# Opening FFN of layer 0: split-precision norm sums, a side PSUM tile for the second gate unit, and earlier weight splitting

A Trainium2 kernel in raw Bass, reviewed for correctness before it was run.

## The reference

~~~python
import math
import jax, jax.numpy as jnp
from jax import lax
import numpy as np
D_MODEL = 1024
BATCH = 1
SEQ = 512
DEPTH = 2
HEAD_DIM = 64
A_GROUPS = ((128, 1), (512, 4), (2048, 16))
A_HEADS_PER_GROUP = 4
A_N_GROUPS = len(A_GROUPS)
A_WIDTH = A_N_GROUPS * A_HEADS_PER_GROUP * HEAD_DIM
A_OUT = A_HEADS_PER_GROUP * HEAD_DIM
BLK = 128
B_CHUNK = 128
B_GROUPS = 4
B_WIDTH = 512
B_GROUP_DIM = B_WIDTH // B_GROUPS
C_WINDOWS = (2, 4, 8, 16)
C_GROUPS = len(C_WINDOWS)
C_WIDTH = 512
C_GROUP_DIM = C_WIDTH // C_GROUPS
N_BRANCH = 3
D_FF = 2816
EPS = 1e-6
Q_OFF = 0
K_OFF = Q_OFF + A_WIDTH
V_OFF = K_OFF + A_WIDTH
UB_OFF = V_OFF + A_WIDTH
VB_OFF = UB_OFF + B_WIDTH
C_OFF = VB_OFF + B_WIDTH
G_OFF = C_OFF + C_WIDTH
IN_WIDTH = G_OFF + N_BRANCH * D_MODEL
kernel_name = "hybrid_dilated_gmlp_pool_macaron"
def rms_norm(x, g):
    xf = x.astype(jnp.float32)
    y = xf * lax.rsqrt(jnp.mean(xf * xf, axis=-1, keepdims=True) + EPS)
    return (y * g.astype(jnp.float32)).astype(x.dtype)
def layer_norm(x, g, b):
    xf = x.astype(jnp.float32)
    mu = jnp.mean(xf, axis=-1, keepdims=True)
    xc = xf - mu
    y = xc * lax.rsqrt(jnp.mean(xc * xc, axis=-1, keepdims=True) + EPS)
    return (y * g.astype(jnp.float32) + b.astype(jnp.float32)).astype(x.dtype)
def swiglu(h, w_gate, w_up, w_down):
    return (jax.nn.silu(h @ w_gate) * (h @ w_up)) @ w_down
def dilated_window_attention(q, k, v, window, dil):
    Bn, S, H, Dh = q.shape
    span = window // dil
    unit = dil * BLK
    S_pad = -(-S // unit) * unit
    L = S_pad // dil
    nb = L // BLK
    def to_strided(t):
        t = jnp.pad(t, ((0, 0), (0, S_pad - S), (0, 0), (0, 0)))
        t = t.reshape(Bn, L, dil, H, Dh).transpose(0, 2, 3, 1, 4)
        return t.reshape(Bn, dil, H, nb, BLK, Dh)
    qs, ks, vs = to_strided(q), to_strided(k), to_strided(v)
    prev = lambda t: jnp.pad(t, ((0, 0), (0, 0), (0, 0), (1, 0), (0, 0), (0, 0)))[:, :, :, :-1]
    kb = jnp.concatenate([prev(ks), ks], axis=4)
    vb = jnp.concatenate([prev(vs), vs], axis=4)
    qi = jnp.arange(BLK)[:, None] + BLK
    kj = jnp.arange(2 * BLK)[None, :]
    dist = qi - kj
    band = (dist >= 0) & (dist <= span)
    blk = jnp.arange(nb)[:, None, None]
    valid = band[None] & ~((blk == 0) & (kj[None] < BLK))
    scale = 1.0 / math.sqrt(Dh)
    s = jnp.einsum('brhnqc,brhnkc->brhnqk', qs, kb,
                   preferred_element_type=jnp.float32) * scale
    s = jnp.where(valid, s, -1e30)
    m = jnp.max(s, axis=-1, keepdims=True)
    p = jnp.exp(s - m)
    l = jnp.sum(p, axis=-1, keepdims=True)
    o = jnp.einsum('brhnqk,brhnkc->brhnqc', p, vb.astype(jnp.float32)) / l
    lse = (m + jnp.log(l))[..., 0]
    o = o.reshape(Bn, dil, H, L, Dh).transpose(0, 3, 1, 2, 4).reshape(Bn, S_pad, H, Dh)[:, :S]
    lse = lse.reshape(Bn, dil, H, L).transpose(0, 3, 1, 2).reshape(Bn, S_pad, H)[:, :S]
    return o, lse
def dilated_attention_mixture(q, k, v):
    outs, lses = [], []
    for g, (window, dil) in enumerate(A_GROUPS):
        o, lse = dilated_window_attention(q[:, :, g], k[:, :, g], v[:, :, g], window, dil)
        outs.append(o)
        lses.append(lse)
    w = jax.nn.softmax(jnp.stack(lses, axis=0), axis=0)
    o = jnp.sum(w[..., None] * jnp.stack(outs, axis=0), axis=0)
    Bn, S = o.shape[:2]
    return o.reshape(Bn, S, A_OUT).astype(q.dtype)
def spatial_gating(u, v, w_s, b_s, ln_g, ln_b):
    v = layer_norm(v, ln_g, ln_b)
    Bn, S, _ = v.shape
    nc = S // B_CHUNK
    vc = v.reshape(Bn, nc, B_CHUNK, B_GROUPS, B_GROUP_DIM)
    causal = jnp.tril(jnp.ones((B_CHUNK, B_CHUNK), dtype=bool))
    w = jnp.where(causal[None], w_s, 0.0).astype(v.dtype)
    mixed = jnp.einsum('gts,bnsgc->bntgc', w, vc) + b_s.T[None, None, :, :, None]
    return u * mixed.reshape(Bn, S, B_WIDTH)
def multiscale_pool(xc, w_c, scale_c):
    Bn, S, _ = xc.shape
    xg = xc.reshape(Bn, S, C_GROUPS, C_GROUP_DIM).astype(jnp.float32)
    cs = jnp.cumsum(xg, axis=1)
    t1 = jnp.arange(1, S + 1, dtype=jnp.float32)
    pooled = []
    for gi, w in enumerate(C_WINDOWS):
        c = cs[:, :, gi]
        shifted = jnp.pad(c, ((0, 0), (w, 0), (0, 0)))[:, :S]
        cnt = jnp.minimum(t1, float(w))[None, :, None]
        pooled.append((c - shifted) / cnt - xg[:, :, gi])
    pooled = jnp.stack(pooled, axis=2)
    y = jnp.einsum('bsgc,gcd->bsgd', pooled, w_c.astype(jnp.float32)) * scale_c.astype(jnp.float32)
    return y.reshape(Bn, S, C_WIDTH).astype(xc.dtype)
def setup_inputs(seed: int = 0) -> dict:
    key = jax.random.key(seed)
    ks = jax.random.split(key, 32)
    f32 = jnp.float32
    nrm = lambda k, shape, fan_in: jax.random.normal(k, shape, f32) * (fan_in ** -0.5)
    gain = lambda k, shape: 1.0 + 0.05 * jax.random.normal(k, shape, f32)
    small = lambda k, shape: 0.01 * jax.random.normal(k, shape, f32)
    L = DEPTH
    return {
        "x": jax.random.normal(ks[0], (BATCH, SEQ, D_MODEL), f32),
        "ffn1_norm": gain(ks[1], (L, D_MODEL)),
        "ffn1_w_gate": nrm(ks[2], (L, D_MODEL, D_FF), D_MODEL),
        "ffn1_w_up": nrm(ks[3], (L, D_MODEL, D_FF), D_MODEL),
        "ffn1_w_down": nrm(ks[4], (L, D_FF, D_MODEL), D_FF),
        "mix_norm": gain(ks[5], (L, D_MODEL)),
        "w_in": nrm(ks[6], (L, D_MODEL, IN_WIDTH), D_MODEL),
        "b_gate": small(ks[7], (L, N_BRANCH * D_MODEL)),
        "b_ln_g": gain(ks[8], (L, B_WIDTH)),
        "b_ln_b": small(ks[9], (L, B_WIDTH)),
        "b_w_s": nrm(ks[10], (L, B_GROUPS, B_CHUNK, B_CHUNK), B_CHUNK),
        "b_b_s": gain(ks[11], (L, B_GROUPS, B_CHUNK)),
        "c_w": nrm(ks[12], (L, C_GROUPS, C_GROUP_DIM, C_GROUP_DIM), C_GROUP_DIM),
        "c_scale": gain(ks[13], (L, C_GROUPS, C_GROUP_DIM)),
        "w_proj_a": nrm(ks[14], (L, A_OUT, D_MODEL), A_OUT),
        "w_proj_b": nrm(ks[15], (L, B_WIDTH, D_MODEL), B_WIDTH),
        "w_proj_c": nrm(ks[16], (L, C_WIDTH, D_MODEL), C_WIDTH),
        "w_out": nrm(ks[17], (L, D_MODEL, D_MODEL), D_MODEL),
        "ffn2_norm": gain(ks[18], (L, D_MODEL)),
        "ffn2_w_gate": nrm(ks[19], (L, D_MODEL, D_FF), D_MODEL),
        "ffn2_w_up": nrm(ks[20], (L, D_MODEL, D_FF), D_MODEL),
        "ffn2_w_down": nrm(ks[21], (L, D_FF, D_MODEL), D_FF),
        "final_norm": gain(ks[22], (D_MODEL,)),
    }
def reference(x, ffn1_norm, ffn1_w_gate, ffn1_w_up, ffn1_w_down, mix_norm, w_in, b_gate,
              b_ln_g, b_ln_b, b_w_s, b_b_s, c_w, c_scale, w_proj_a, w_proj_b, w_proj_c,
              w_out, ffn2_norm, ffn2_w_gate, ffn2_w_up, ffn2_w_down, final_norm):
    Bn, S, D = x.shape
    for i in range(DEPTH):
        x = x + 0.5 * swiglu(rms_norm(x, ffn1_norm[i]), ffn1_w_gate[i], ffn1_w_up[i], ffn1_w_down[i])
        h = rms_norm(x, mix_norm[i])
        z = h @ w_in[i]
        qkv_shape = (Bn, S, A_N_GROUPS, A_HEADS_PER_GROUP, HEAD_DIM)
        q = z[..., Q_OFF:K_OFF].reshape(qkv_shape)
        k = z[..., K_OFF:V_OFF].reshape(qkv_shape)
        v = z[..., V_OFF:UB_OFF].reshape(qkv_shape)
        y_a = dilated_attention_mixture(q, k, v)
        uv = jax.nn.gelu(z[..., UB_OFF:C_OFF], approximate=False)
        y_b = spatial_gating(uv[..., :B_WIDTH], uv[..., B_WIDTH:], b_w_s[i], b_b_s[i],
                             b_ln_g[i], b_ln_b[i])
        y_c = multiscale_pool(z[..., C_OFF:G_OFF], c_w[i], c_scale[i])
        gates = jax.nn.sigmoid(z[..., G_OFF:] + b_gate[i]).reshape(Bn, S, N_BRANCH, D)
        merged = (gates[:, :, 0] * (y_a @ w_proj_a[i])
                  + gates[:, :, 1] * (y_b @ w_proj_b[i])
                  + gates[:, :, 2] * (y_c @ w_proj_c[i]))
        x = x + merged @ w_out[i]
        x = x + 0.5 * swiglu(rms_norm(x, ffn2_norm[i]), ffn2_w_gate[i], ffn2_w_up[i], ffn2_w_down[i])
    return rms_norm(x, final_norm)
_drawn_inputs = setup_inputs
def setup_inputs(seed=0):
    import zlib
    import numpy as np
    out = dict(_drawn_inputs(seed))
    spreads = {}
    factors = {'b_gate': 8.0,
     'b_ln_g': 4.196,
     'b_ln_b': 31.628,
     'b_b_s': 2.793,
     'c_scale': 2.969,
     'ffn2_norm': 3.483}
    for name, (base, spread) in spreads.items():
        noise = np.random.default_rng([zlib.crc32(name.encode()), seed]).standard_normal(out[name].shape)
        drawn = base * np.exp(spread * noise) if base else spread * noise
        out[name] = __import__('jax').numpy.asarray(drawn.astype(out[name].dtype))
    for name, factor in factors.items():
        out[name] = (out[name] * factor).astype(out[name].dtype)
    return out
~~~

## The kernel before

This version passed the check below.

Parts that the change does not touch are left out, as marked.

~~~python
from contextlib import ExitStack, contextmanager
import concourse.bass as bass
from concourse import mybir
F32 = mybir.dt.float32
F32R = mybir.dt.float32r
BF16 = mybir.dt.bfloat16
I32 = mybir.dt.int32
ALU = mybir.AluOpType
ACT = mybir.ActivationFunctionType
P = 128
EPS = 1e-6
HEAD_DIM = 64
HEADS = 4
GROUPS = 3
WINDOW0 = 128
RES = 4
CHUNK = 128
POOL_WINDOWS = (2, 4, 8, 16)
PAD = 16
MASKED = -1e30
UNIT_K = 8
UNIT_N = 256
# ... lines 23 to 46 left out
def trunk(nc, x, ffn1_norm, ffn1_w_gate, ffn1_w_up, ffn1_w_down, mix_norm, w_in, b_gate, b_ln_g,
          b_ln_b, b_w_s, b_b_s, c_w, c_scale, w_proj_a, w_proj_b, w_proj_c, w_out, ffn2_norm,
          ffn2_w_gate, ffn2_w_up, ffn2_w_down, final_norm, out):
    DEPTH, D, FF = ffn1_w_gate.shape
    S = x.shape[1]
    KD = D // P
    KF = FF // P
    FF_UNITS = FF // UNIT_N
    D_PAIRS = D // UNIT_N
    TILES = S // P
    A_OUT = HEADS * HEAD_DIM
    A_WIDTH = GROUPS * A_OUT
    BW = b_ln_g.shape[1]
    KA, KB = A_OUT // P, BW // P
    Q_OFF, K_OFF, V_OFF = 0, A_WIDTH, 2 * A_WIDTH
    UB_OFF = 3 * A_WIDTH
    VB_OFF, C_OFF, G_OFF = UB_OFF + BW, UB_OFF + 2 * BW, UB_OFF + 3 * BW
    ATT = HEADS * RES
    PAIRS = ATT // 2
    NEAR = 3 * P
    HQ = P // 2
    KEYS = NEAR + 2 * P
    QK_UNITS = ((0, 1), (2, 3), (4, 5))
    PART_PAIRS = ((0, 3), (3, 7), (7, 11))
    PART_AT = (0, 10, 22)
    DOWN_K = [(2 * p0, 2 * p1) for p0, p1 in PART_PAIRS]
    HALF = x.shape[1] // 2
    KH = KD // 2
    Q = KH * P
    T1_, T3_, T2_, T4_, B11_, B21_, B22_ = (i * Q for i in range(7))
    A11_, A12_, A22_, S1_, S2_, S3_, S4_ = range(7)
    HI_ORDER = (A11_, A12_, A22_, S1_, S3_, S2_, S4_)
    assert (S, D, TILES, RES, KD) == (4 * P, 8 * P, 4, 4, 8) and len(DOWN_K) == 3
    assert FF % UNIT_N == 0 and D_PAIRS == 4 and BW == 2 * UNIT_N == S
    with ExitStack() as ctx:
# ... lines 82 to 84 left out
        KB_ = 1024
# ... lines 86 to 103 left out
        M = 118 * KB_
# ... lines 105 to 133 left out
        UNIT = UNIT_K * UNIT_N
# ... lines 135 to 137 left out
        CP = PAD + S
# ... lines 139 to 143 left out
        V_SIDES = (1, 0, 0)
# ... lines 145 to 167 left out
        T_FINAL = DEPTH * KD
        T_MIX = T_FINAL + KD
        T_FFN2 = T_MIX + DEPTH * KD
        T_BGATE = T_FFN2 + DEPTH * KD
        T_CSCALE = T_BGATE + DEPTH * 3 * KD
        N_VEC = T_CSCALE + DEPTH * KB
        GAINS = DEPTH * KD
        assert N_VEC <= P
        psum = [ctx.enter_context(nc.psum_tensor(f"psum{s}", [P, 2 * S], F32)) for s in range(2)]
        side = [ctx.enter_context(nc.psum_tensor(f"side{s}", [P, 2 * S], F32)) for s in range(2)]
        def sem(name):
            return ctx.enter_context(nc.semaphore(name))
# ... lines 180 to 251 left out
        PHASE = 6 * 2 * 3 * KD
        SCORES_AT = (10, 48, 86, 124, 162, 194, 226, 258)
        TURNS_AT = (38, 76, 114, 152, 185, 217, 249, 281)
        MASK_STEPS = 1 + P // RES + (RES - 1) + 6 * RES
        OUT_DVE = ((0, 0, D // 2), (0, D // 2, D), (2, 0, D), (3, 0, D // 2))
        OUT_ACT = ((1, 0, D // 2), (1, D // 2, D), (3, D // 2, D))
        SUMS_AT = D - P
        OUT_BANKS = (0, 2, 0, 1)
# ... lines 260 to 388 left out
        def _(pool):
# ... lines 390 to 392 left out
            fill(ones[:, :], 1.0)
            pool.wait_ge(consts_made, 2)
            nc.gpsimd.affine_select(out=ident[:, :], in_=ident[:, :], compare_op=ALU.not_equal, fill=1.0,
                                    base=0, pattern=[[-1, P]], channel_multiplier=1).then_inc(consts_made, 1)
            fill(masks[:, :], 0.0)
            pool.wait_ge(consts_made, 4)
            nc.gpsimd.memset(masks[:, NEAR + P:KEYS], MASKED).then_inc(mask_step, 1)
            n = 1
            for d in range(0, P, RES):
                m2 = masks[:, NEAR + P:KEYS]
                pool.wait_ge(mask_step, n)
                nc.gpsimd.affine_select(out=m2, in_=m2, compare_op=ALU.not_equal, fill=0.0, base=-d,
                                        pattern=[[-1, P]], channel_multiplier=1).then_inc(mask_step, 1)
                n += 1
            pool.wait_ge(mask_step, n)
            for r in range(1, RES):
                nc.gpsimd.tensor_copy(masks[:, r * KEYS + NEAR + P:(r + 1) * KEYS], masks[:, NEAR + P:KEYS]).then_inc(mask_step, 1)
                n += 1
            for r in range(RES):
                near = masks[:, r * KEYS + P:r * KEYS + NEAR]
                for sign, base_ in ((1, r - P), (-1, P + WINDOW0 - r)):
                    nc.gpsimd.affine_select(out=near, in_=near, compare_op=ALU.is_ge, fill=MASKED, base=base_,
                                            pattern=[[-sign, 2 * P]], channel_multiplier=RES * sign).then_inc(mask_step, 1)
                    n += 1
                    pool.wait_ge(mask_step, n)
                ends = masks[:, r * KEYS:r * KEYS + P]
                for sign, base_, fill_ in ((1, r, MASKED), (-1, WINDOW0 - r, MASKED), (-1, 3 * P - 1 - r, 0.0)):
                    nc.gpsimd.affine_select(out=ends, in_=ends, compare_op=ALU.is_ge, fill=fill_, base=base_,
                                            pattern=[[-sign, P]], channel_multiplier=RES * sign).then_inc(mask_step, 1)
                    n += 1
                    pool.wait_ge(mask_step, n)
                m1 = masks[:, r * KEYS + NEAR:r * KEYS + NEAR + P]
                nc.gpsimd.affine_select(out=m1, in_=m1, compare_op=ALU.is_ge, fill=MASKED, base=0,
                                        pattern=[[-1, P]], channel_multiplier=1).then_inc(mask_step, 1)
                n += 1
            assert n == MASK_STEPS
            for layer in range(DEPTH):
                pool.wait_ge(side_evacuated[1], 4 + layer * 4 + (2 * layer + 1) * (PART_PAIRS[2][1] - PART_PAIRS[1][0]))
                nc.gpsimd.affine_select(out=w_sT[:, :], in_=w_sT[:, :], compare_op=ALU.is_ge, fill=0.0, base=0,
                                        pattern=[[0, KB], [1, CHUNK]], channel_multiplier=-1).then_inc(w_sT_made, 1)
        @block.tensor
        def _(pe):
            counts = {k: Count() for k in ("ev0", "ev1", "sv0", "sv1", "h", "acc", "act", "w_sT", "pooled",
                                           "vb", "p", "pT", "head", "y", "merged", "unit7", "s", "acc_split")}
            counts["unit"] = Count(2)
            pe_slot = [0]
            def begin(s):
                pe.wait_ge(evacuated[s], counts[f"ev{s}"].next())
                return psum[s]
            def begin_side(s):
                pe.wait_ge(side_evacuated[s], counts[f"sv{s}"].next())
                return side[s]
            def unit(third=False):
                pe.wait_ge(split_made, counts["unit"].next())
                slot = pe_slot[0]
                pe_slot[0] = 1 - slot
                return (w_hi_3, w_lo_3) if third else (w_hi[slot], w_lo[slot])
            def columns(dst, w, x_hi, x_lo, ks, first, last, x_k0=0, need=None, pause=None, halves=False):
                whi, wlo = w
                order = [(c, k) for c in range(2) for k in ks]
                if need:
                    order = [(c, k) for part in (ks[:-2], ks[-2:]) for c in range(2) for k in part]
                for at, (c, k) in enumerate(order):
                    if c == 0 and need:
                        need(k)
                    if at == 6 and pause:
                        pause()
                    a = slice(k * UNIT_N + c * P, k * UNIT_N + (c + 1) * P)
                    b = slice((x_k0 + k) * S, (x_k0 + k + 1) * S)
                    for n, (l, r) in enumerate(((whi, x_hi), (whi, x_lo), (wlo, x_hi))):
                        mm = nc.tensor.matmul(dst[:, c * S:(c + 1) * S], l[:, a], r[:, b],
                                              start=first and k == ks[0] and n == 0,
                                              stop=last and k == ks[-1] and n == 2)
                    if halves and c == 0 and k == ks[-1]:
                        mm.then_inc(last_half_done, 1)
# ... lines 468 to 470 left out
                for k in range(KD):
                    for n, (l, r) in enumerate(((whi, h_hi), (whi, h_lo), (wlo, h_hi))):
                        mm = nc.tensor.matmul(o, l[:, k * P:(k + 1) * P], r[:, k * S:(k + 1) * S],
                                              start=(k == 0 and n == 0), stop=(k == KD - 1 and n == 2))
                return mm
            def need_h(k):
                if k % 2 == 0:
                    pe.wait_ge(h_ready, counts["h"].next())
            def norm_sums(by_token):
                first = counts["acc"].now() == 0
                pe.wait_ge(acc_ready, counts["acc"].next(1 + KD))
                o = begin_side(0)
                if first:
                    mm = nc.tensor.matmul(o[:, 0:S], ones[:, :], acc[:, :], start=True, stop=True)
                else:
                    pe.wait_ge(acc_split, counts["acc_split"].next())
                    nc.tensor.matmul(o[:, 0:S], ones_r[:, :], acc_hi[:, :], start=True, stop=False)
                    mm = nc.tensor.matmul(o[:, 0:S], ones_r[:, :], acc_lo[:, :], start=False, stop=True)
                if by_token:
                    mm = token_sums(o, S)
                mm.then_inc(side_done[0], 1)
            def token_sums(o, at_col):
                for t in range(TILES):
                    mm = nc.tensor.matmul(o[:, at_col + t:at_col + t + 1], acc[:, t * P:(t + 1) * P], ones[:, 0:1],
                                          start=True, stop=True)
                return mm
            def open_ffn():
                o = begin(0)
                columns(o, unit(), h_hi, h_lo, range(KD), True, True, need=need_h).then_inc(unit_done, 1)
            def product(o, col, x, w_h, w_l):
                for k in range(KH):
# ... lines 502 to 506 left out
            def unit7(n, s0):
# ... lines 508 to 520 left out
                product(o, HALF, A12_, w(B21_), b_lo(1, 0)).then_inc(product_done, 1)
                pe.wait_ge(part_made, 3 * m + 2)
                product(o, 0, S2_, w(T2_), t_lo(T2_)).then_inc(product_done, 1)
                product(o, 2 * HALF, S3_, w(T3_), t_lo(T3_)).then_inc(product_done, 1)
                product(o, 3 * HALF, S1_, w(T1_), t_lo(T1_)).then_inc(product_done, 1)
                pe.wait_ge(part_made, 3 * m + 3)
                product(o2, 0, A22_, w(T4_), t_lo(T4_)).then_inc(product_done, 1)
                unit()
                product(o2, HALF, S4_, w(B22_), b_lo(1, 1)).then_inc(unit_done, 1)
            def ffn():
                s0 = 1 - pe_slot[0]
                o = begin(1)
                columns(o, unit(), h_hi, h_lo, range(KD), True, True,
                        pause=lambda: norm_sums(False)).then_inc(unit_done, 1)
                for n in range(2, 2 * PART_PAIRS[0][1]):
                    columns(begin(n % 2), unit(), h_hi, h_lo, range(KD), True, True).then_inc(unit_done, 1)
                for b, (p0, p1) in enumerate(PART_PAIRS):
                    if b == 1:
                        pe.wait_ge(s_ready, counts["s"].next())
                    if b > 0:
                        for n in range(PART_AT[b], PART_AT[b] + 2 * (p1 - p0)):
                            unit7(n, s0)
                    def need_act(k):
                        if k % 2 == 0:
                            pe.wait_ge(act_ready, counts["act"].next())
                    for d in range(D_PAIRS):
# ... lines 547 to 551 left out
                        columns(o, (whi, wlo), act_hi, act_lo, ks, True, True, need=need_act if d == 0 else None,
                                halves=b == len(PART_PAIRS) - 1).then_inc(unit_done, 1)
            pe.wait_ge(consts_made, 3)
            def turn_in(d, o):
# ... lines 556 to 566 left out
            pe.wait_ge(gains_loaded, 16)
            nc.tensor.transpose(psum[0][:, 0:GAINS], vectors[0:GAINS, :], ident[0:GAINS, 0:GAINS]).then_inc(vectors_turned, 1)
            keep_running(10)
            turn_in(1, begin_side(1))
# ... lines 571 to 573 left out
            for q in range(D_PAIRS):
# ... lines 575 to 581 left out
                for c in range(2):
                    for k in (2 * q, 2 * q + 1):
                        if c == 0:
                            pe.wait_ge(first_h, k + 1)
                        a = slice(k * UNIT_N + c * P, k * UNIT_N + (c + 1) * P)
                        for n, (l, r) in enumerate(((w_hi[0], h_hi), (w_hi[0], h_lo), (w_lo[0], h_hi))):
                            mm = nc.tensor.matmul(o[:, c * S:(c + 1) * S], l[:, a], r[:, k * S:(k + 1) * S],
                                                  start=(k == 0 and n == 0), stop=(k == KD - 1 and n == 2))
            mm.then_inc(unit_done, 1)
            pe.wait_ge(vectors_loaded, 16 * 5)
            nc.tensor.transpose(begin_side(1)[:, 0:N_VEC], vectors[0:N_VEC, :], ident[0:N_VEC, 0:N_VEC]).then_inc(vectors_turned, 1)
            for layer in range(DEPTH):
                ffn()
                o = begin(0)
                columns(o, unit(), h_hi, h_lo, range(KD), True, True, need=need_h).then_inc(unit_done, 1)
                norm_sums(True)
                pe.wait_ge(head_made, counts["head"].now(1))
                pe.wait_ge(params_loaded, 16 * 5 + layer * (16 * 5))
                o = begin_side(1)
                for g in range(KB):
                    mm = nc.tensor.transpose(o[:, g * P:(g + 1) * P], w_s[:, g * P:(g + 1) * P], ident[:, :])
                mm.then_inc(side_done[1], 1)
                o = begin(1)
                columns(o, unit(), h_hi, h_lo, range(KD), True, True).then_inc(unit_done, 1)
                def pool_out(s):
                    pe.wait_ge(pooled, counts["pooled"].next(2))
# ... lines 608 to 613 left out
                for u in range(2):
                    o = begin(u)
                    columns(o, unit(third=u == 1), h_hi, h_lo, range(KD), True, True).then_inc(unit_done, 1)
                    pool_out(u)
                def rows():
# ... lines 619 to 622 left out
                    for t in range(TILES):
# ... lines 624 to 630 left out
                        if t % 2:
                            mm.then_inc(unit_done, 1)
                def mix_chunks(s):
                    o = begin_side(s)
# ... lines 635 to 641 left out
                def turn_values(u):
                    pe.wait_ge(evacuated[u % 2], counts[f"ev{u % 2}"].now(1))
                    o = begin_side(V_SIDES[u])
                    for r in range(RES):
# ... lines 646 to 707 left out
                def turn_pair(n):
                    pe.wait_ge(p_made, counts["p"].next())
                    if n == 0:
                        pe.wait_ge(side_evacuated[1], counts["sv1"].now(1))
                    for c in range(KEYS // P):
                        mm = nc.tensor.transpose(side[1][:, c * P:(c + 1) * P], p_tile[0][:, c * P:(c + 1) * P], ident[:, :])
# ... lines 714 to 719 left out
                def value_pair(n):
                    jp, r = divmod(n, RES)
                    pe.wait_ge(pT_made, counts["pT"].next())
                    pe.wait_ge(side_evacuated[0], counts["sv0"].now(1 if n == PAIRS - 1 else 0))
                    pe.wait_ge(head_made, counts["head"].next())
                    parts = ((0, 1, P, 0, P), (0, 2, 2 * P, 0, P), (0, 0, 0, 0, HQ), (0, 3, HQ, HQ, P),
# ... lines 726 to 741 left out
                value_pair(PAIRS - 1)
                def project(last_head=False):
                    columns(begin(1), unit(), yb_hi, yb_lo, range(KB), True, True).then_inc(unit_done, 1)
                    if last_head:
                        pe.wait_ge(head_made, counts["head"].now(1))
                    columns(begin(0), unit(), ya_hi, ya_lo, range(KA), True, True).then_inc(unit_done, 1)
                    columns(begin(1), unit(), yc_hi, yc_lo, range(KB), True, True).then_inc(unit_done, 1)
                pe.wait_ge(y_ready, counts["y"].next(2))
                project(True)
                with rounds(pe, D_PAIRS - 1, counts, unit=6, ev0=3, ev1=3):
                    for s in (0, 1, 0):
                        columns(begin(s), unit(), h_hi, h_lo, range(KD), True, True).then_inc(unit_done, 1)
                    project()
                counts["merged"].next(D_PAIRS)
                def need_merged(k):
                    if k % 2 == 0:
                        pe.wait_ge(merged_ready, counts["merged"].now(k // 2 + 1 - D_PAIRS))
                for s in OUT_BANKS:
                    o = begin(s) if s < 2 else begin_side(0)
                    columns(o, unit(), m_hi, m_lo, range(KD), True, True, need=need_merged).then_inc(unit_done, 1)
                open_ffn()
                ffn()
                if layer < DEPTH - 1:
                    open_ffn()
            def turn(t, k0, k1):
                o = (side + psum)[t]
                for k in range(k0, k1):
                    mm = nc.tensor.transpose(o[:, k * P:(k + 1) * P], xT[:, k * S + t * P:k * S + (t + 1) * P], ident[:, :])
                return mm
            pe.wait_ge(h_ready, counts["h"].next(D_PAIRS - 1))
            for t in range(TILES):
                begin_side(t) if t < 2 else begin(t - 2)
                turn(t, 0, KD - 2)
            pe.wait_ge(acc_ready, counts["acc"].next(1 + KD))
            token_sums(psum[1], SUMS_AT).then_inc(sums_made, 1)
            pe.wait_ge(h_ready, counts["h"].next())
# ... lines 778 to 782 left out
        def _(act):
# ... lines 784 to 786 left out
            slot = [0]
            def split(k=UNIT_K, n=UNIT_N, parts=1, home=None, before=0):
                s = slot[0]
                slot[0] = 1 - s
                act.wait_ge(raw_loaded[s], counts[f"raw{s}"].next(16 * parts))
                act.wait_ge(unit_done, counts["unit"].now(2 - before))
                nc.scalar.activation((home[0] if home else w_hi[s])[:, 0:k * n], raw[s][:, 0:k * n], ACT.Copy).then_inc(hi_made, 1)
            def taken(s):
                if s < 2:
                    act.wait_ge(evacuated[s], counts[f"ev{s}"].next())
                else:
                    act.wait_ge(side_evacuated[s - 2], counts[f"se{s - 2}"].next())
            norms = [1]
            def input_hi(gain, d):
                for c in range(2):
                    a = bass.ds(d * (2 * S) + c * S, S)
                    mm = nc.scalar.activation(h_hi[:, a], xT[:, a], ACT.Copy,
                                              scale=table[:, bass.ds(gain + 2 * d + c, 1)])
                mm.then_inc(h_hi_made, 1)
            def square(d, sq):
                nc.scalar.activation(sq[:, :], pair(xT, d), ACT.Square).then_inc(sq_made, 1)
            def residual(gain, d, s):
                taken(s)
                square(d, us)
                input_hi(gain, d)
                if d == D_PAIRS - 1:
                    norms[0] += 1
                    act.wait_ge(acc_ready, norms[0] * (1 + KD))
                    nc.scalar.activation(acc_hi[:, :], acc[:, :], ACT.Copy).then_inc(acc_hi_made, 1)
            def last_residual(d, s):
                if d == D_PAIRS - 1:
                    act.wait_ge(x_half, 1)
                    nc.scalar.activation(us[:, 0:S], xT[:, 2 * d * S:(2 * d + 1) * S], ACT.Square).then_inc(sq_made, 1)
                    taken(s)
                    nc.scalar.activation(us[:, S:2 * S], xT[:, (2 * d + 1) * S:(2 * d + 2) * S], ACT.Square).then_inc(sq_made, 1)
                else:
                    taken(s)
                    square(d, us)
            def root(cols=None):
                counts["sd0"].next()
                act.wait_ge(side_evacuated[0], counts["se0"].next())
                if cols is not None:
                    nc.scalar.activation(cols, cols, ACT.Sqrt)
                nc.scalar.activation(rstd[:, :], rstd[:, :], ACT.Sqrt).then_inc(std_made, 1)
            def step(k=UNIT_K, n=UNIT_N, parts=1, home=None, before=0):
                split(k, n, parts, home, before)
                counts["unit"].next()
            widths = [k1 - k0 for k0, k1 in DOWN_K]
            def ffn(layer, gain, last):
                g0 = counts["unit"].now()
                s0 = 1 - slot[0] if last else slot[0]
                def sums_hi(made, which):
                    act.wait_ge(s_made, counts["s"].now(made))
                    for q in which:
                        a = slice(q * KH * HALF, (q + 1) * KH * HALF)
                        nc.scalar.activation(s_hi[:, a], s_sum[:, a], ACT.Copy).then_inc(s_hi_made, 1)
                def silu():
                    nc.scalar.activation(gs[:, :], gs[:, :], ACT.Silu).then_inc(silu_made, 1)
                def inner(i):
                    first = i == 0
                    if not (first and not last):
                        split()
                    counts["unit"].next()
                    split(UNIT_K if i < PART_PAIRS[0][1] - 1 else DOWN_K[0][1])
                    counts["unit"].next()
                    if first:
                        root()
                    act.wait_ge(evacuated[0], counts["ev0"].next())
                    silu()
                    counts["ev1"].next()
                    if i == 2:
                        sums_hi(1, HI_ORDER[0:2])
                def inner_hi(i):
                    act.wait_ge(act_made, counts["act"].next())
                    nc.scalar.activation(pair(act_hi, i), us[:, :], ACT.Copy).then_inc(act_hi_made, 1)
                def done(n):
                    act.wait_ge(unit_done, g0 + n + 3)
                def hi(dst, src):
                    nc.scalar.activation(dst, src, ACT.Copy).then_inc(hi_made, 1)
                def hi_b1(n):
                    w_raw, w_lo_, t, t_lo, w = buffers7(n, s0)
# ... lines 868 to 879 left out
                def up_hi(i):
                    counts["ev1"].next()
                    counts["se1"].next()
                    act.wait_ge(act_made, counts["act"].next())
                    nc.scalar.activation(pair(act_hi, i), us[:, :], ACT.Copy).then_inc(act_hi_made, 1)
                def split_d(k, d):
                    r, w, _ = home_d(d, slot[0])
# ... lines 887 to 889 left out
                    else:
                        act.wait_ge(raw_loaded[r], counts[f"raw{r}"].next(16))
                    act.wait_ge(unit_done, counts["unit"].now(2))
                    a = slice(0, k * UNIT_N)
                    hi(w[:, a], (raw7 if d == 1 else raw[r])[:, a])
# ... lines 895 to 960 left out
            X_IN = (side[0], side[1], psum[1], side[0])
# ... lines 962 to 996 left out
            for layer in range(DEPTH):
# ... lines 998 to 1136 left out
                ffn(layer, layer * KD + (T_FFN1 + KD), True)
            act.wait_ge(evacuated[1], counts["ev1"].next())
            nc.scalar.activation(norm_cols, norm_cols, ACT.Sqrt).then_inc(std_made, 1)
            act.wait_ge(rstd_made, 1 + 3 * DEPTH)
# ... lines 1141 to 1147 left out
        def _(dve):
# ... lines 1149 to 1153 left out
            slot = [0]
            def side_out(s, ins):
                ins.then_inc(side_evacuated[s], 1)
                return counts[f"se{s}"].next()
            def chain(ins):
                ins.then_inc(dve_step, 1)
                dve.wait_ge(dve_step, counts["step"].next())
            def split(k=UNIT_K, n=UNIT_N, home=None):
                s = slot[0]
                slot[0] = 1 - s
                dve.wait_ge(hi_made, counts["hi"].next())
                a = slice(0, k * n)
                hi, lo = home or (w_hi[s], w_lo[s])
                nc.vector.tensor_tensor(lo[:, a], raw[s][:, a], hi[:, a].bitcast(F32), ALU.subtract).then_inc(split_made, 1)
            def step(k=UNIT_K, n=UNIT_N):
                split(k, n)
                done()
            def done():
                dve.wait_ge(unit_done, counts["unit"].next() + 2)
            def evac(s, ins):
                ins.then_inc(evacuated[s], 1)
                return counts[f"ev{s}"].next()
            rstd2 = rstd[:, :].unsqueeze(1).broadcast_to([P, 2, S])
            def two(t):
                return t.rearrange("p (c s) -> p c s", s=S)
            def scaled(dst, s):
                return nc.vector.tensor_tensor(dst, two(psum[s][:, :]), rstd2, ALU.mult)
            def residual(scale, gain, d, s):
                take(scale, d, s)
                add_squares(us)
                input_lo(gain, d)
                if d == D_PAIRS - 1:
                    dve.wait_ge(acc_hi_made, counts["acc_hi"].next())
                    nc.vector.tensor_tensor(acc_lo[:, :], acc[:, :], acc_hi[:, :].bitcast(F32), ALU.subtract).then_inc(acc_split, 1)
            def last_residual(scale, d, s):
                if d == D_PAIRS - 1:
                    for c in range(2):
                        if c == 0:
                            dve.wait_ge(last_half_done, DEPTH * 2 * D_PAIRS)
                        else:
                            done()
                        x_, src = xT[:, (2 * d + c) * S:(2 * d + c + 1) * S], psum[s][:, c * S:(c + 1) * S]
                        i_ = nc.vector.scalar_tensor_tensor(x_, src, scale, x_, ALU.mult, ALU.add)
                        if c == 0:
                            i_.then_inc(x_half, 1)
                    dve.wait_ge(evacuated[s], evac(s, i_))
                    for c in range(2):
                        dve.wait_ge(sq_made, counts["sq"].next())
                        dve.wait_ge(acc_ready, counts["acc"].now())
                        nc.vector.tensor_tensor(acc[:, :], acc[:, :], us[:, c * S:(c + 1) * S], ALU.add).then_inc(acc_ready, 1)
                        counts["acc"].next()
                else:
# ... lines 1206 to 1211 left out
            def take(scale, d, s):
# ... lines 1213 to 1217 left out
                if s < 2:
                    v_ = evac(s, i_)
                    dve.wait_ge(evacuated[s], v_)
                else:
                    v_ = side_out(s - 2, i_)
                    dve.wait_ge(side_evacuated[s - 2], v_)
            def input_lo(gain, d):
                dve.wait_ge(h_hi_made, counts["h_hi"].next())
                for c in range(2):
                    a = bass.ds(d * (2 * S) + c * S, S)
# ... lines 1228 to 1230 left out
            def add_squares(sq):
                dve.wait_ge(sq_made, counts["sq"].next())
                for c in range(2):
                    dve.wait_ge(acc_ready, counts["acc"].now())
                    nc.vector.tensor_tensor(acc[:, :], acc[:, :], sq[:, c * S:(c + 1) * S], ALU.add).then_inc(acc_ready, 1)
                    counts["acc"].next()
            def clear_acc():
                nc.vector.memset(acc[:, :], 0.0).then_inc(acc_ready, 1)
                counts["acc"].next()
            def inverse_root(by_token):
                dve.wait_ge(side_done[0], counts["side0"].next())
                if by_token:
                    nc.vector.tensor_scalar(norm_cols, side[0][:, S:S + TILES], 1.0 / D, EPS, ALU.mult, ALU.add)
                side_out(0, nc.vector.tensor_scalar(rstd[:, :], side[0][:, 0:S], 1.0 / D, EPS, ALU.mult, ALU.add))
                dve.wait_ge(std_made, counts["std"].next())
                if by_token:
                    nc.vector.reciprocal(norm_cols, norm_cols)
                nc.vector.reciprocal(rstd[:, :], rstd[:, :]).then_inc(rstd_made, 1)
                dve.wait_ge(rstd_made, counts["rstd"].next())
            def ffn(layer, own, gain, last):
                g0 = counts["unit"].now()
                s0 = 1 - slot[0] if last else slot[0]
                def normalise_input(ks):
                    s_ = s_sum[:, :].rearrange("p (q k t) -> p q k t", q=7, k=KH)
                    for k in ks:
                        dst = s_[:, A11_:S4_ + 1:S4_ - A11_, k, :] if k < KH else s_[:, A12_:A22_ + 1, k - KH, :]
                        i_ = nc.vector.scalar_tensor_tensor(dst, xT[:, k * S:(k + 1) * S].rearrange("p (h t) -> p h t", h=2),
                                                            table[:, own + k:own + k + 1],
                                                            rstd[:, :].rearrange("p (h t) -> p h t", h=2), ALU.mult, ALU.mult)
                    return i_
                def quarter(q):
# ... lines 1262 to 1280 left out
                def behind_pair(i):
                    if i == 1:
                        normalise_input(range(KH, KD)).then_inc(s_made, 1)
                        dve.wait_ge(s_made, layer * 6 + (3 if last else 0) + 1)
                def act_lo_part(i):
                    dve.wait_ge(act_hi_made, counts["act_hi"].next())
                    nc.vector.tensor_tensor(pair(act_lo, i), us[:, :], pair(act_hi, i).bitcast(F32),
                                            ALU.subtract).then_inc(act_ready, 1)
                def inner(i):
                    first = i == 0
                    if not (first and not last):
                        split()
                    if first:
                        split()
                        inverse_root(False)
                    done()
                    evac(0, scaled(two(gs[:, :]), 0))
                    if not first:
                        split(UNIT_K if i < PART_PAIRS[0][1] - 1 else DOWN_K[0][1])
                    while_up(i)
                    done()
                    v_ = evac(1, scaled(two(us[:, :]), 1))
                    dve.wait_ge(evacuated[1], v_)
                    dve.wait_ge(silu_made, counts["silu"].next())
                    nc.vector.tensor_tensor(us[:, :], us[:, :], gs[:, :], ALU.mult).then_inc(act_made, 1)
                    act_lo_part(i)
                    behind_pair(i)
                def t_sums(n):
                    w_raw, w_lo_, t, t_lo, w = buffers7(n, s0)
                    i = index7(n) % 3
                    dve.wait_ge(loaded7[i], counts[f"l{i}"].next(16))
                    b = blocks(w_raw)
                    chain(nc.vector.tensor_tensor(t[:, 0:2 * Q].rearrange("p (h k n) -> p h k n", h=2, n=P), b[:, :, :, 1, :],
                                                  b[:, 0].rearrange("p k c n -> p c k n"), ALU.subtract))
                    i_ = nc.vector.tensor_tensor(tile7(t, T2_), tile7(t, T3_), b[:, 0, :, 0, :], ALU.add)
                    i_.then_inc(t_made, 1)
                    dve.wait_ge(t_made, counts["t"].next())
                    nc.vector.tensor_tensor(tile7(t, T4_), b[:, 1, :, 0, :], tile7(t, T2_), ALU.subtract).then_inc(t_made, 1)
                    dve.wait_ge(t_made, counts["t"].next())
                def lo_first(n):
                    w_raw, w_lo_, t, t_lo, w = buffers7(n, s0)
                    dve.wait_ge(hi_made, counts["hi"].next())
                    nc.vector.tensor_tensor(blocks(w_lo_)[:, :, :, 0, :], blocks(w_raw)[:, :, :, 0, :], w[:, B11_:B11_ + 2 * Q].bitcast(F32)
                                            .rearrange("p (h k n) -> p h k n", h=2, n=P), ALU.subtract).then_inc(part_made, 1)
                    dve.wait_ge(hi_made, counts["hi"].next())
                    nc.vector.tensor_tensor(t_lo[:, 0:3 * Q], t[:, 0:3 * Q], w[:, 0:3 * Q].bitcast(F32),
                                            ALU.subtract).then_inc(part_made, 1)
                def lo_rest(n):
                    w_raw, w_lo_, t, t_lo, w = buffers7(n, s0)
                    dve.wait_ge(hi_made, counts["hi"].next())
                    nc.vector.tensor_tensor(t_lo[:, T4_:T4_ + Q], t[:, T4_:T4_ + Q], w[:, T4_:T4_ + Q].bitcast(F32),
                                            ALU.subtract).then_inc(part_made, 1)
                    dve.wait_ge(hi_made, counts["hi"].next())
                    nc.vector.tensor_tensor(blocks(w_lo_)[:, 1, :, 1, :], blocks(w_raw)[:, 1, :, 1, :], tile7(w, B22_).bitcast(F32), ALU.subtract).then_inc(split_made, 1)
                def split_d(k, d):
                    r, w, lo = home_d(d, slot[0])
# ... lines 1337 to 1339 left out
                    nc.vector.tensor_tensor(lo[:, a], (raw7 if d == 1 else raw[r])[:, a], w[:, a].bitcast(F32),
                                            ALU.subtract).then_inc(split_made, 1)
                    if d == 1:
                        counts["l0"].next(16)
# ... lines 1344 to 1426 left out
            X_IN = (side[0], side[1], psum[1], side[0])
# ... lines 1428 to 1705 left out
_INS = ["x", "ffn1_norm", "ffn1_w_gate", "ffn1_w_up", "ffn1_w_down", "mix_norm", "w_in", "b_gate", "b_ln_g",
        "b_ln_b", "b_w_s", "b_b_s", "c_w", "c_scale", "w_proj_a", "w_proj_b", "w_proj_c", "w_out", "ffn2_norm",
        "ffn2_w_gate", "ffn2_w_up", "ffn2_w_down", "final_norm"]
def kernel(**inputs):
# ... lines 1710 to 1715 left out
    for name in _INS:
        a = _np.ascontiguousarray(inputs[name])
        arrays[f"in_{name}_dram"] = a
        args.append(nc.dram_tensor(f"in_{name}_dram", a.shape, _mybir.dt.from_np(a.dtype), kind="ExternalInput").ap())
    shape = inputs["x"].shape
    out = nc.dram_tensor("out_0_dram", shape, _mybir.dt.float32, kind="ExternalOutput").ap()
# ... lines 1722 to 1725 left out
~~~

## The change

The change removes stalls at the start of the first FFN. Its norm sum now uses the same hi/lo f32r pair of matmuls as every later `norm_sums` call, in place of one full fp32 matmul, and it sits later inside the second weight unit so that the split has time to arrive. The second gate unit goes to `side[1]`, so TensorE need not wait for `psum[0]`, whose evacuation depends on the reciprocal root. The split of the unit after that moves ahead in ScalarE and VectorE, and Pool's wait on `side_evacuated[1]` rises by one for the extra evacuation.

~~~diff
--- before.py
+++ after.py
@@ -426,9 +426,9 @@
                                         pattern=[[-1, P]], channel_multiplier=1).then_inc(mask_step, 1)
                 n += 1
             assert n == MASK_STEPS
             for layer in range(DEPTH):
-                pool.wait_ge(side_evacuated[1], 4 + layer * 4 + (2 * layer + 1) * (PART_PAIRS[2][1] - PART_PAIRS[1][0]))
+                pool.wait_ge(side_evacuated[1], 5 + layer * 4 + (2 * layer + 1) * (PART_PAIRS[2][1] - PART_PAIRS[1][0]))
                 nc.gpsimd.affine_select(out=w_sT[:, :], in_=w_sT[:, :], compare_op=ALU.is_ge, fill=0.0, base=0,
                                         pattern=[[0, KB], [1, CHUNK]], channel_multiplier=-1).then_inc(w_sT_made, 1)
         @block.tensor
         def _(pe):
@@ -446,17 +446,17 @@
                 pe.wait_ge(split_made, counts["unit"].next())
                 slot = pe_slot[0]
                 pe_slot[0] = 1 - slot
                 return (w_hi_3, w_lo_3) if third else (w_hi[slot], w_lo[slot])
-            def columns(dst, w, x_hi, x_lo, ks, first, last, x_k0=0, need=None, pause=None, halves=False):
+            def columns(dst, w, x_hi, x_lo, ks, first, last, x_k0=0, need=None, pause=None, halves=False, pause_at=6):
                 whi, wlo = w
                 order = [(c, k) for c in range(2) for k in ks]
                 if need:
                     order = [(c, k) for part in (ks[:-2], ks[-2:]) for c in range(2) for k in part]
                 for at, (c, k) in enumerate(order):
                     if c == 0 and need:
                         need(k)
-                    if at == 6 and pause:
+                    if at == pause_at and pause:
                         pause()
                     a = slice(k * UNIT_N + c * P, k * UNIT_N + (c + 1) * P)
                     b = slice((x_k0 + k) * S, (x_k0 + k + 1) * S)
                     for n, (l, r) in enumerate(((whi, x_hi), (whi, x_lo), (wlo, x_hi))):
@@ -476,17 +476,13 @@
             def need_h(k):
                 if k % 2 == 0:
                     pe.wait_ge(h_ready, counts["h"].next())
             def norm_sums(by_token):
-                first = counts["acc"].now() == 0
                 pe.wait_ge(acc_ready, counts["acc"].next(1 + KD))
                 o = begin_side(0)
-                if first:
-                    mm = nc.tensor.matmul(o[:, 0:S], ones[:, :], acc[:, :], start=True, stop=True)
-                else:
-                    pe.wait_ge(acc_split, counts["acc_split"].next())
-                    nc.tensor.matmul(o[:, 0:S], ones_r[:, :], acc_hi[:, :], start=True, stop=False)
-                    mm = nc.tensor.matmul(o[:, 0:S], ones_r[:, :], acc_lo[:, :], start=False, stop=True)
+                pe.wait_ge(acc_split, counts["acc_split"].next())
+                nc.tensor.matmul(o[:, 0:S], ones_r[:, :], acc_hi[:, :], start=True, stop=False)
+                mm = nc.tensor.matmul(o[:, 0:S], ones_r[:, :], acc_lo[:, :], start=False, stop=True)
                 if by_token:
                     mm = token_sums(o, S)
                 mm.then_inc(side_done[0], 1)
             def token_sums(o, at_col):
@@ -526,15 +522,16 @@
                 pe.wait_ge(part_made, 3 * m + 3)
                 product(o2, 0, A22_, w(T4_), t_lo(T4_)).then_inc(product_done, 1)
                 unit()
                 product(o2, HALF, S4_, w(B22_), b_lo(1, 1)).then_inc(unit_done, 1)
-            def ffn():
+            def ffn(opening):
                 s0 = 1 - pe_slot[0]
                 o = begin(1)
                 columns(o, unit(), h_hi, h_lo, range(KD), True, True,
-                        pause=lambda: norm_sums(False)).then_inc(unit_done, 1)
+                        pause=lambda: norm_sums(False), pause_at=11 if opening else 6).then_inc(unit_done, 1)
                 for n in range(2, 2 * PART_PAIRS[0][1]):
-                    columns(begin(n % 2), unit(), h_hi, h_lo, range(KD), True, True).then_inc(unit_done, 1)
+                    o = begin_side(1) if opening and n == 2 else begin(n % 2)
+                    columns(o, unit(), h_hi, h_lo, range(KD), True, True).then_inc(unit_done, 1)
                 for b, (p0, p1) in enumerate(PART_PAIRS):
                     if b == 1:
                         pe.wait_ge(s_ready, counts["s"].next())
                     if b > 0:
@@ -590,9 +587,9 @@
             mm.then_inc(unit_done, 1)
             pe.wait_ge(vectors_loaded, 16 * 5)
             nc.tensor.transpose(begin_side(1)[:, 0:N_VEC], vectors[0:N_VEC, :], ident[0:N_VEC, 0:N_VEC]).then_inc(vectors_turned, 1)
             for layer in range(DEPTH):
-                ffn()
+                ffn(layer == 0)
                 o = begin(0)
                 columns(o, unit(), h_hi, h_lo, range(KD), True, True, need=need_h).then_inc(unit_done, 1)
                 norm_sums(True)
                 pe.wait_ge(head_made, counts["head"].now(1))
@@ -759,9 +756,9 @@
                 for s in OUT_BANKS:
                     o = begin(s) if s < 2 else begin_side(0)
                     columns(o, unit(), m_hi, m_lo, range(KD), True, True, need=need_merged).then_inc(unit_done, 1)
                 open_ffn()
-                ffn()
+                ffn(False)
                 if layer < DEPTH - 1:
                     open_ffn()
             def turn(t, k0, k1):
                 o = (side + psum)[t]
@@ -795,9 +792,13 @@
                 if s < 2:
                     act.wait_ge(evacuated[s], counts[f"ev{s}"].next())
                 else:
                     act.wait_ge(side_evacuated[s - 2], counts[f"se{s - 2}"].next())
-            norms = [1]
+            norms = [0]
+            def sum_hi():
+                norms[0] += 1
+                act.wait_ge(acc_ready, norms[0] * (1 + KD))
+                nc.scalar.activation(acc_hi[:, :], acc[:, :], ACT.Copy).then_inc(acc_hi_made, 1)
             def input_hi(gain, d):
                 for c in range(2):
                     a = bass.ds(d * (2 * S) + c * S, S)
                     mm = nc.scalar.activation(h_hi[:, a], xT[:, a], ACT.Copy,
@@ -809,11 +810,9 @@
                 taken(s)
                 square(d, us)
                 input_hi(gain, d)
                 if d == D_PAIRS - 1:
-                    norms[0] += 1
-                    act.wait_ge(acc_ready, norms[0] * (1 + KD))
-                    nc.scalar.activation(acc_hi[:, :], acc[:, :], ACT.Copy).then_inc(acc_hi_made, 1)
+                    sum_hi()
             def last_residual(d, s):
                 if d == D_PAIRS - 1:
                     act.wait_ge(x_half, 1)
                     nc.scalar.activation(us[:, 0:S], xT[:, 2 * d * S:(2 * d + 1) * S], ACT.Square).then_inc(sq_made, 1)
@@ -833,8 +832,9 @@
                 counts["unit"].next()
             widths = [k1 - k0 for k0, k1 in DOWN_K]
             def ffn(layer, gain, last):
                 g0 = counts["unit"].now()
+                opening = layer == 0 and not last
                 s0 = 1 - slot[0] if last else slot[0]
                 def sums_hi(made, which):
                     act.wait_ge(s_made, counts["s"].now(made))
                     for q in which:
@@ -843,17 +843,24 @@
                 def silu():
                     nc.scalar.activation(gs[:, :], gs[:, :], ACT.Silu).then_inc(silu_made, 1)
                 def inner(i):
                     first = i == 0
-                    if not (first and not last):
+                    if not (first and not last) and not (opening and i == 1):
                         split()
                     counts["unit"].next()
                     split(UNIT_K if i < PART_PAIRS[0][1] - 1 else DOWN_K[0][1])
                     counts["unit"].next()
                     if first:
+                        if opening:
+                            sum_hi()
                         root()
-                    act.wait_ge(evacuated[0], counts["ev0"].next())
+                    if opening and i == 1:
+                        act.wait_ge(side_evacuated[1], counts["se1"].next())
+                    else:
+                        act.wait_ge(evacuated[0], counts["ev0"].next())
                     silu()
+                    if opening and first:
+                        split()
                     counts["ev1"].next()
                     if i == 2:
                         sums_hi(1, HI_ORDER[0:2])
                 def inner_hi(i):
@@ -1182,10 +1189,12 @@
                 take(scale, d, s)
                 add_squares(us)
                 input_lo(gain, d)
                 if d == D_PAIRS - 1:
-                    dve.wait_ge(acc_hi_made, counts["acc_hi"].next())
-                    nc.vector.tensor_tensor(acc_lo[:, :], acc[:, :], acc_hi[:, :].bitcast(F32), ALU.subtract).then_inc(acc_split, 1)
+                    sum_lo()
+            def sum_lo():
+                dve.wait_ge(acc_hi_made, counts["acc_hi"].next())
+                nc.vector.tensor_tensor(acc_lo[:, :], acc[:, :], acc_hi[:, :].bitcast(F32), ALU.subtract).then_inc(acc_split, 1)
             def last_residual(scale, d, s):
                 if d == D_PAIRS - 1:
                     for c in range(2):
                         if c == 0:
@@ -1248,8 +1257,9 @@
                 nc.vector.reciprocal(rstd[:, :], rstd[:, :]).then_inc(rstd_made, 1)
                 dve.wait_ge(rstd_made, counts["rstd"].next())
             def ffn(layer, own, gain, last):
                 g0 = counts["unit"].now()
+                opening = layer == 0 and not last
                 s0 = 1 - slot[0] if last else slot[0]
                 def normalise_input(ks):
                     s_ = s_sum[:, :].rearrange("p (q k t) -> p q k t", q=7, k=KH)
                     for k in ks:
@@ -1287,23 +1297,30 @@
                     nc.vector.tensor_tensor(pair(act_lo, i), us[:, :], pair(act_hi, i).bitcast(F32),
                                             ALU.subtract).then_inc(act_ready, 1)
                 def inner(i):
                     first = i == 0
-                    if not (first and not last):
+                    if not (first and not last) and not (opening and i == 1):
                         split()
                     if first:
+                        if opening:
+                            sum_lo()
                         split()
                         inverse_root(False)
                     done()
-                    evac(0, scaled(two(gs[:, :]), 0))
+                    if opening and i == 1:
+                        side_out(1, nc.vector.tensor_tensor(two(gs[:, :]), two(side[1][:, :]), rstd2, ALU.mult))
+                    else:
+                        evac(0, scaled(two(gs[:, :]), 0))
                     if not first:
                         split(UNIT_K if i < PART_PAIRS[0][1] - 1 else DOWN_K[0][1])
                     while_up(i)
                     done()
                     v_ = evac(1, scaled(two(us[:, :]), 1))
                     dve.wait_ge(evacuated[1], v_)
                     dve.wait_ge(silu_made, counts["silu"].next())
                     nc.vector.tensor_tensor(us[:, :], us[:, :], gs[:, :], ALU.mult).then_inc(act_made, 1)
+                    if opening and first:
+                        split()
                     act_lo_part(i)
                     behind_pair(i)
                 def t_sums(n):
                     w_raw, w_lo_, t, t_lo, w = buffers7(n, s0)
~~~

## The check

The check is the build for the chip, then a run in the instruction-level simulator with its race detector on. The run must end, and the outputs must be finite and agree with the reference within bounds. The ways it can end:

A. it passes
B. a data race: two accesses to the same memory (SBUF, PSUM or DRAM) that nothing orders, a PSUM bank conflict among them
C. a semaphore race: a wait that different increments can meet, or an increment or clear that is not ordered with a wait and can change what the wait sees
D. deadlock or hang: instructions wait on each other for ever, whether the build finds the cycle, the simulator stops, or the run times out
E. NaN or inf turns up in an output or on the way
F. wrong values: finite, but they differ from the reference by more than the check allows
G. a read of memory that was never written or still holds another tile's data, or an access out of bounds
H. the build refuses the kernel: no space, an operand or instruction that the hardware rules do not allow, or a check of the builder such as low-precision accumulation
I. the chip stops the program with an error

## The review, before the run

**`side[1]`, the new tenant.** PE takes it with `begin_side(1) if opening and n == 2`. DVE reads it after `done()` for unit 2 and releases it with `side_out(1, ...)`. ACT waits on `side_evacuated[1]` with `counts["se1"].next()` before `silu()`. All three counters move by one.

The old Pool target for layer 0 is 4 + 8 = 12: three opening releases, eight unit7 releases and the w_sT copy. The new total is 13 and layer 1 moves from 32 to 33, which `5 + layer * 4 + ...` gives. `turn_pair` uses `counts["sv1"].now(1)`, so it follows PE's counter.

The tile is [P, 2*S] fp32, two banks, the same shape as `psum[0]`. Each column half stays in one bank.

**`psum[0]`, one tenancy fewer.** Unit 0 still releases it. Unit 4 now takes the `begin(0)` count that unit 2 took. DVE skips `evac(0)` and ACT skips `ev0` at i == 1. The three agree.

**Weight units.** `inner(i)` splits one unit ahead: its first split is for unit 2i+1 and its second for 2i+2.
- The moved split is unit 3. At its new place ACT's unit counter is g0+2, as before, so it waits for `unit_done` g0+4, which is unit 1 done. Unit 1 is the previous user of that slot.
- `hi_made` is raised for units 2, 3, 4 in that order, and DVE consumes them in that order. Slots toggle in the same order.
- ACT raises unit 3's hi before it waits in `inner_hi(0)` for `act_made`. DVE raises `act_made` before waiting for that hi, so there is no cycle.

**Norm sums.** ACT does split 2, `sum_hi`, `root`. DVE does `sum_lo`, split 2, `inverse_root`. PE waits for `acc_split` inside unit 1, and ACT's split 2 needs only unit 0 done, so the chain is acyclic.
- `norms = [0]` makes the first wait 9 and the next 18, where the old start of 1 made the first wait 18.
- There are six `norm_sums` calls for two layers. `acc_split` is raised once in the opening plus five times in `residual`. The last FFN uses `last_residual` and raises none.
- Reuse of `acc_hi` and `acc_lo` is ordered: ACT has passed `root()` and DVE has passed `side_done[0]`, both after PE's read.
- DVE's read of `acc` follows `acc_hi_made`, which follows `acc_ready` at 9.

**PSUM accumulation.** `pause_at=11` falls at c=1, k=3. The norm matmuls open a group in a `side[0]` bank while unit 1's group is open in `psum[1]`. The Trainium skill's PSUM page says a starting matmul clears written-bits only in its own bank, so neither disturbs the other.

**`gs` and `us`.** DVE rewrites `gs` at i == 1 only after `act_lo_part(0)`, which waits for ACT. Silu waits for the new release. Safe.

**Numerics.** The hi/lo sum is the scheme all later `norm_sums` calls already use.

**What rests on code not shown.**
1. The evacuation of the second `vectors` transpose, also in `side[1]`, must precede DVE's wait for unit 2. Formerly it only had to precede the first unit7 use of that tile. If it sits later, PE and DVE deadlock. The natural places, the prelude or `while_up(0)`, are early enough.
2. ACT's `se1` must be exact on entry. `up_hi` advances it without waiting, so an inexact start could have gone unnoticed. Too low would let silu race the write of `gs`; too high would hang.
3. `ones_r`, `acc_hi` and `acc_lo` are now live in the opening. `ones_r` must be written before the first `acc_split`, and none may overlay `vectors` unless its transpose is ordered before the write. Input staging is safe, since `acc_ready` at 9 follows those transposes.
4. An absolute wait elsewhere on `evacuated[0]` or `side_evacuated[1]` would be off by one. The visible one was adjusted.

The place that deserves least trust is the new tenancy of `side[1]`, in particular its hand-over from the `vectors` transpose and ACT's starting `se1`. Every visible count closes.

A 0.68, B 0.10, C 0.05, D 0.09, E 0.01, F 0.03, G 0.01, H 0.02, I 0.01

Forecast: A.

## The result

The version failed with a data race.

~~~text
RaceCondition: Single-core race (core 0)
WRITE(wide_60) without proper synchronization with prior op READ(wide_60) which is DVE instruction #52, but this WRITE is only synchronized with DVE instructions through #51.
Prior Instruction I-16042 : DVE TensorTensor wait:S[act_hi_made]>=1 out=[dt.float32r@act_lo_70_set:[[4096, 128], [1, 1024]]] in=[dt.float32@wide_60_set+1536:[[2560, 128], [1, 1024]], dt.float32@act_hi_69_set:[[4096, 128], [1, 1024]]] op=AluOpType.subtract  update:S[act_ready]++1
Current Instruction I-16052 : DVE TensorTensor wait:S[unit_done]>=6 out=[dt.float32@wide_60_set+1536:[[2560, 128], [1, 1024]]] in=[dt.float32@psum1_set:[[1024, 128], [1, 1024]], dt.float32@rstd_58_set:[[512, 128], [0, 2], [1, 512]]] op=AluOpType.mult  update:S[evacuated1]++1
~~~

## The repair

A later version passed the same check. Against the failing version:

~~~diff
--- before.py
+++ after.py
@@ -1308,18 +1308,20 @@
                     done()
                     if opening and i == 1:
                         side_out(1, nc.vector.tensor_tensor(two(gs[:, :]), two(side[1][:, :]), rstd2, ALU.mult))
                     else:
                         evac(0, scaled(two(gs[:, :]), 0))
                     if not first:
                         split(UNIT_K if i < PART_PAIRS[0][1] - 1 else DOWN_K[0][1])
                     while_up(i)
                     done()
+                    if opening and i == 1:
+                        dve.wait_ge(act_ready, 1)
                     v_ = evac(1, scaled(two(us[:, :]), 1))
                     dve.wait_ge(evacuated[1], v_)
                     dve.wait_ge(silu_made, counts["silu"].next())
                     nc.vector.tensor_tensor(us[:, :], us[:, :], gs[:, :], ALU.mult).then_inc(act_made, 1)
                     if opening and first:
                         split()
                     act_lo_part(i)
                     behind_pair(i)
                 def t_sums(n):
~~~

## Why

**The fault.** In the opening FFN, moving one weight split removed the only edge that ordered a read of `us` before the next write of `us`. Both accesses are on VectorE, but the detector does not take VectorE's program order as ordering. It needs a semaphore that proves the earlier instruction finished.

The read is in `act_lo_part(i)`: `nc.vector.tensor_tensor(pair(act_lo, i), us[:, :], pair(act_hi, i).bitcast(F32), ALU.subtract).then_inc(act_ready, 1)`. The tool's prior instruction waits for `act_hi_made` >= 1, so it is the trip i == 0.

The write is `v_ = evac(1, scaled(two(us[:, :]), 1))`, which reads `psum1` and raises `evacuated1`. It waits for `unit_done` >= 6. ACT's `done(n)` puts the completion of unit n at g0 + n + 3, so with g0 = 0 this is unit 3, the second `done()` of the trip i == 1.

**What ordered them before.** VectorE issued `act_lo_part(0)`, then the first `split()` of `inner(1)`, which is unit 3. That split raises `split_made`, and PE starts unit 3 only after `pe.wait_ge(split_made, counts["unit"].next())`. PE's `unit_done` for unit 3 therefore proved that this split had finished, and with it every earlier VectorE instruction, `act_lo_part(0)` among them. VectorE's own `done()` for unit 3 carried that proof back to the write of `us`. No line states this edge; it was a by-product of the split's position.

**What the change did.** In trip 0 the order became the multiply that raises `act_made`, then `if opening and first: split()`, then `act_lo_part(i)`. The split of unit 3 now comes just before the read. `unit_done` >= 6 proves VectorE completion only up to that split.

The message says exactly this: the read is DVE instruction #52 and the write is synchronized "only ... through #51". `split` emits one VectorE instruction, immediately ahead of `act_lo_part`, so #51 is the moved split.

The visible waits between the two add nothing later. ACT raises `hi_made` for unit 4 without waiting for `act_ready`. The release of `side[1]` lets ACT run silu, but `silu_made` is awaited only after the write.

Other trips keep the edge. From i == 2 onwards `inner(i)` begins with `split()` again, after `act_lo_part(i - 1)`. The non-opening FFN never moves it.

**The repair.** One pair of lines does all the work: `if opening and i == 1: dve.wait_ge(act_ready, 1)`, placed before the evacuation into `us`. The first increment of `act_ready` belongs to the reported read, so the wait is the missing read-before-write edge, stated directly. This is a true ordering and not a silencing of the checker. It cannot deadlock VectorE by itself, because the increment comes from an earlier instruction of the same queue.

The rest of the change is identical in the version that passed: the `side[1]` tenancy, the adjusted Pool wait, `sum_hi`, `sum_lo`, `pause_at` and the moved split itself. None of it needed correction for this check.

**Not settled.** The body of `while_up` is left out. The message shows that it supplies no sufficient edge in this trip, but not which instructions it places between the read and the write.

## On a chip

Probably only the checker objects: VectorE is a strict FIFO, and at least two other VectorE instructions, the `side[1]` evacuation and the split of unit 4, stand between the read and the overwrite of `us`. The Trainium skill's VectorE page ("VectorE: DVE Perf Modes") measured unsynchronised same-engine hazards as stale reads after a write, which one intervening VectorE instruction removed; it does not measure a write after a read, and nothing here was run on a chip.

## The review in hindsight

The step that went wrong is the paragraph headed "`gs` and `us`": "DVE rewrites `gs` at i == 1 only after `act_lo_part(0)`, which waits for ACT. Silu waits for the new release. Safe." The heading names both buffers, but the argument covers only `gs`. For `us`, `act_lo_part(0)` is itself the last reader, so its wait for ACT says nothing about its own completion.

The moved split was checked for weight slots, `hi_made` order and cycles: "DVE raises `act_made` before waiting for that hi, so there is no cycle." It was assumed that the split served nothing but its weights. Following `split_made` to PE's `unit()` and back through `done()` would have shown that it also certified every VectorE instruction ahead of it, and that `act_lo_part(0)` had just fallen behind it.

The kernel gives a hint that queue order is not trusted: `dve.wait_ge(evacuated[1], v_)` waits for VectorE's own increment.

The counter arithmetic was right, and so was the conclusion on the `side[1]` tenancy; the repaired version passed with all of it unchanged. The place named as least trustworthy was not the one that failed, and B was given 0.10.

## What to carry to other kernels

When an instruction that raises a semaphore moves earlier in its engine's queue, list the instructions it has jumped over. Any wait that reached back through that increment no longer covers them by that path. For each one, check its reads and writes against the next access to the same buffer, on the same engine too, and name the wait that now orders the pair. If none remains, wait on the overtaken instruction's own increment, as the repair does with `act_ready`.
